# A change to a kernel

A Trainium2 kernel in raw Bass. Each change is traced through the code before it is run; then its result is given, and at the end why.

## The inputs

From the reference program:

~~~python
D_MODEL = 1024
BATCH = 1
SEQ = 256
DEPTH = 1
HEAD_DIM = 64
DILATED_GROUPS = ((128, 1), (512, 4), (2048, 16))
N_DIL = len(DILATED_GROUPS)
HEADS_PER_GROUP = 8
N_ATTN_HEADS = N_DIL * HEADS_PER_GROUP
ATTN_WIDTH = N_ATTN_HEADS * HEAD_DIM
ATTN_OUT_WIDTH = HEADS_PER_GROUP * HEAD_DIM
ATTN_BLOCK = 128
N_REL_BUCKETS = 32
REL_MAX_DISTANCE = 2048
D_INNER = 2 * D_MODEL
SSM_HEAD_DIM = 64
N_SSM_HEADS = D_INNER // SSM_HEAD_DIM
N_SSM_GROUPS = 4
HEADS_PER_SSM_GROUP = N_SSM_HEADS // N_SSM_GROUPS
D_STATE = 128
CONV_WIDTH = 4
SSD_CHUNK = 128
XBC_WIDTH = D_INNER + 2 * N_SSM_GROUPS * D_STATE
N_BRANCHES = 2
D_FF = -(-8 * D_MODEL // (3 * 256)) * 256
IN_PROJ_WIDTH = 3 * ATTN_WIDTH + D_INNER + XBC_WIDTH + N_SSM_HEADS + N_BRANCHES * D_MODEL
EPS = 1e-6
DEPTH_2 = 4
GRID_W = 64
CTX_LEN = 256
N_MIXERS = 3
D_FF_2 = 4 * D_MODEL
GLA_HEADS = 4
GLA_KEY_DIM = D_MODEL // 2
GLA_VAL_DIM = D_MODEL
GLA_DK = GLA_KEY_DIM // GLA_HEADS
GLA_DV = GLA_VAL_DIM // GLA_HEADS
def setup_inputs(seed=0):
    out = dict(first_inputs(seed))
    for name, value in second_inputs(seed + 1).items():
        if name != "x":
            out[name + "_2"] = value
    return out
def setup_inputs(seed=0):
    import zlib
    import numpy as np
    out = dict(_drawn_inputs(seed))
    spreads = {}
    factors = {'norm1_w': 2.782,
     'conv_b': 3.427,
     'ssm_norm_w': 4.72,
     'norm2_w': 3.795,
     'g_norm_mix_2': 5.091,
     'g_norm_mlp_2': 3.401,
     'gla_b_g_2': 4.261,
     'gla_g_head_2': 8.0,
     'conv_b_pw1_2': 43.289,
     'conv_b_dw_2': 37.326,
     'conv_ln_g_2': 43.538,
     'conv_ln_b_2': 178.795,
     'conv_b_pw2_2': 64.0,
     'attn_g_q_2': 28.379,
     'attn_g_k_2': 25.991,
     'd_skip': 2.9}
    for name, (base, spread) in spreads.items():
        noise = np.random.default_rng([zlib.crc32(name.encode()), seed]).standard_normal(out[name].shape)
        drawn = base * np.exp(spread * noise) if base else spread * noise
        out[name] = __import__('jax').numpy.asarray(drawn.astype(out[name].dtype))
    for name, factor in factors.items():
        out[name] = (out[name] * factor).astype(out[name].dtype)
    return out
~~~

## The kernel

This version passes the check below. Parts that the changes do not touch are left out, as marked.

~~~python
from contextlib import ExitStack
import numpy as np
import concourse.bass as bass
from concourse import mybir
F32 = mybir.dt.float32
F32R = mybir.dt.float32r
ALU = mybir.AluOpType
ACT = mybir.ActivationFunctionType
AX = mybir.AxisListType
P = 128
D = 1024
KC = D // P
S = 256
T2 = 2 * S
# ... lines 15 to 21 left out
HD = 64
GROUP_HEADS = 8
DILATIONS = (1, 4, 16)
NG = len(DILATIONS)
# ... lines 26 to 39 left out
GH = 4
DV = 256
GCH = 64
# ... lines 43 to 53 left out
VEC, NVEC = layout([
# ... lines 55 to 59 left out
CST, NCST = layout([("ident", P), ("ones", P), ("tri", P), ("blocks", P), ("causal", GCH), ("anticausal", GCH),
# ... lines 61 to 107 left out
class Role:
    def __init__(self, eng, sems):
        self.eng, self.sems, self.n = eng, sems, {}
    def value(self, key):
        return self.n.get(key, 0)
    def next(self, name, k=1, key=None):
        key = key or "w " + name
        self.n[key] = self.n.get(key, 0) + k
        return self.sems[name], self.value(key)
    def made(self, name, k=1):
        self.n["m " + name] = self.n.get("m " + name, 0) + k
        return self.sems[name], k
    def answered(self, made, taken):
        return self.sems[taken], self.value("m " + made)
    def own(self, name):
        return self.sems[name], self.value("m " + name)
SEMS = (["raw_loaded%d" % i for i in range(RAW)] + [
    "first_loaded", "params_loaded", "tables_loaded", "x_loaded", "ctx_loaded", "first_summed", "rel_table", "rel_stored", "rel_loaded0", "rel_loaded1", "wg2_loaded",
    "rope_loaded", "result_ready", "stored",
    "cond_ready", "mod_ready", "mod_taken", "mod_rows", "mod_rows_taken", "hi_ready", "lo_ready", "chunk_ready", "chunk_taken", "part_ready", "part_hi", "part_lo",
    "dve_step", "act_step", "norm_input", "square_ready", "square_summed", "sum_ready", "stat_read", "rstd_ready",
    "gate_ready", "rel_rows", "cin_ready", "conv_ready", "xbc_ready",
    "scores_ready", "piece_ready", "fill_taken", "z_sig", "z_gated", "logits_taken", "neg_max", "exp_ready", "recip_ready", "probs_ready", "turned_ready",
    "turned_taken", "values_ready",
    "y_gated", "gates_used", "dt_abs", "dt_log", "dta_ready", "sums_ready", "xs_turned", "xs_taken", "b_turned", "b_taken",
    "toend_in", "toend_exp", "toend_ready", "state_ready", "state_taken", "cb_ready", "cb_taken",
    "spread_ready", "gap_ready", "decay_ready", "spread_exp", "mix_ready", "y_ready", "y_taken",
    "zg_ready", "z_ready", "zlog_ready", "cum_ready", "expb_ready", "gaps_ready", "kd_exp", "kd_ready",
# ... lines 136 to 142 stand in the diff
        u.extend((what, k) for k in range(n))
    run("q", 6)
    run("k", 6)
    run("v", 6)
# ... lines 147 to 218 left out
def place(nc, ctx):
    b = Buffers()
    def sb(stack, name, shape, dt=F32):
        return stack.enter_context(nc.sbuf_tensor(name, shape, dt))
    b.vec = sb(ctx, "vec", [P, NVEC])
    b.cst = sb(ctx, "cst", [P, NCST])
# ... lines 225 to 228 left out
    b.part = [sb(ctx, f"part{i}", [P, T2]) for i in range(4)]
# ... lines 230 to 234 left out
    b.sg = [sb(ctx, f"sg{i}", [P, T2]) for i in range(2)]
    b.small = sb(ctx, "small", [P, 64])
# ... lines 237 to 243 left out
            b.bias = [sb(st, "bias", [P, 2 * NG, S])[:], b.x[:, 0:2 * NG, S:T2]]
# ... lines 245 to 271 left out
    with ExitStack() as st:
# ... lines 273 to 278 left out
        two = lambda name, shape: [[sb(st, f"{name}{i}{j}", shape) for j in range(2)] for i in range(2)]
# ... lines 280 to 282 left out
        b.gs2 = [[b.sg[i][:, j * DV:(j + 1) * DV] for j in range(2)] for i in range(2)]
# ... lines 284 to 288 left out
        b.tapw = [sb(st, f"tapw{i}", [P, 4 * n, 32]) for i, n in enumerate(TAP_GROUPS)]
    with ExitStack() as st:
        b.rope = sb(st, "rope", [P, P + 2 * S])
        b.aqk = sb(st, "aqk", [P, 12, T2])
# ... lines 293 to 299 stand in the diff
PIECES = ((0, 2, 7, 0), (1, 0, 6, 0), (0, 0, 4, 0), (1, 1, 6, S), (0, 1, 4, S), (1, 2, 7, S))
# ... lines 301 to 309 stand in the diff
def chunks_of(n):
    return [j for j in range(2 * KC) if parts_by(n - 1) < 4 * (j + 1) <= parts_by(n)]
def gates_of(b, n):
    if n < 4:
        return b.x[:, 2 * n:2 * n + 2, S:T2]
    if n < 6:
        return b.sg[n - 4][:].rearrange("p (a t) -> p a t", t=S)
# ... lines 317 to 325 left out
        return [b.silu[:, KC - 1 - n, :] for n in range(5)]
    return [a[:] for a in b.part] + [b.rstd[:]]
def join_bank(k):
    return 4 if k < KC - 2 else k - (KC - 2)
# ... lines 330 to 335 stand in the diff
    sp.dma_start(b.x[:, :, 0:S], dram["x"][:, :, 0:S]).then_inc(R.sems["x_loaded"], 16)
    sp.dma_start(b.cst[:, o:o + w], dram["cst"][:, o:o + w]).then_inc(R.sems["first_loaded"], 16)
    sp.dma_start(b.vec[:, 0:KC], dram["vec"][:, 0:KC]).then_inc(R.sems["first_loaded"], 16)
    wall, ring = dram["wall"], dram["ring"]
    split, plain, at = places(ring)
    for pos in range(len(ring)):
# ... lines 342 to 349 left out
        if pos == 1:
            sp.dma_start(b.vec[:, KC:NVEC], dram["vec"][:, KC:NVEC]).then_inc(R.sems["params_loaded"], 16)
            sp.dma_start(b.cst[:, 0:o], dram["cst"][:, 0:o]).then_inc(R.sems["params_loaded"], 16)
            sp.dma_start(b.cst[:, o + w:NCST], dram["cst"][:, o + w:NCST]).then_inc(R.sems["params_loaded"], 16)
# ... lines 354 to 362 left out
def products(nc, b, R, pe, ring):
    mm = nc.tensor.matmul
    g = {"chunks": 0, "unit": 0, "norms": 0, "mods": 0}
    split, plain, at = places(ring)
    bank = b.bank
    cst = lambda name: b.cst[:, CST[name][0]:CST[name][0] + CST[name][1]]
    ident, ones, tri = cst("ident"), cst("ones"), cst("tri")
    def three(out, w, x, first, last):
        (wh, wl), (xh, xl) = w, x
        mm(out, wh, xh, start=first, stop=False)
        mm(out, wh, xl, start=False, stop=False)
        return mm(out, wl, xh, start=False, stop=last)
    def unit(x, t, kc=KC, k0=0, tokens_out=False, fresh=False, single=False,
# ... lines 376 to 378 left out
        for c in range(1 if single else 2):
# ... lines 380 to 389 left out
            else:
                tiles = t // P // 2
# ... lines 392 to 417 left out
        for _ in range(n):
# ... lines 419 to 450 left out
    def norm_sum(t, n=KC):
# ... lines 452 to 457 left out
        mm(bank[4][:, 0:t], ones, b.part[(n - 1) % 2][:, 0:t], start=False, stop=True).then_inc(*R.made("sum_ready"))
# ... lines 459 to 464 left out
    stage(6, b.xn1, S, fresh=True)
# ... lines 466 to 468 left out
    for gr in range(NG):
        last = mm(bank[(4, 6, 7)[gr]][0:GROUP_HEADS, 0:384], b.relb[:, gr * GROUP_HEADS:(gr + 1) * GROUP_HEADS],
                  b.rel[:, 0:384], start=True, stop=True)
    last.then_inc(*R.made("rel_rows"))
    stage(6, b.xn1, S)
    stage(6, b.xn1, S, tokens_out=True)
# ... lines 475 to 494 left out
        for _ in range(n):
            next(parts, None)
    def scores(n):
        j, qt = PAIRS[n]
        nk = P * (qt + 1)
        if n:
            pe.wait_ge(*R.next("logits_taken"))
        for odd, gr, o, col in PIECES:
            c, base = gr * 4 + j, HD * odd
            if (odd, gr) == (1, 2):
                pe.wait_ge(*R.own("piece_ready"))
            last = mm(bank[o][:, col:col + nk], b.qk[base:base + HD, c, qt * P:(qt + 1) * P],
                      b.qk[base:base + HD, 12 + c, 0:nk], start=True, stop=True)
# ... lines 508 to 511 left out
    def values(n):
        j, qt = PAIRS[n]
        pe.wait_ge(R.sems["turned_taken"], sum(len(turned_groups(q)) for _, q in PAIRS[:n + 1]))
        if qt == 0 and j:
            pe.wait_ge(R.sems["part_ready"], KC + j)
        tiles = [(gr, kt) for gr in range(NG) for kt in range(qt + 1)]
        for i, (gr, kt) in enumerate(tiles):
            for odd in range(2):
                base, col = HD * odd, (gr * GROUP_HEADS + 2 * j + odd) * HD
                last = mm(bank[5][base:base + HD, qt * P:(qt + 1) * P], b.v[:, kt, col:col + HD],
                          b.turned[:, odd * len(tiles) + i, :], start=(i == 0), stop=(i == len(tiles) - 1))
                if i == len(tiles) - 1:
                    last.then_inc(*R.made("values_ready"))
    def turn(n):
        j, qt = PAIRS[n]
        for group in turned_groups(qt):
            m = R.value("m turned_ready")
# ... lines 529 to 538 stand in the diff
    for n in range(len(PAIRS)):
        if n + 1 < len(PAIRS):
            scores(n + 1)
# ... lines 542 to 554 stand in the diff
    pe.wait_ge(R.sems["chunk_taken"], 2 * at["gates"])
    def turn_xs(n):
        ct, gr = n // SSM_G, n % SSM_G
        if n >= 2:
            pe.wait_ge(*R.next("xs_taken"))
        for c in range(4):
            last = nc.tensor.transpose(bank[4 + gr % 2][:, c * P:(c + 1) * P],
                                       b.xs[:, gr * 4 + c, ct * P:(ct + 1) * P], ident)
        last.then_inc(*R.made("xs_turned"))
    def cb(ct):
        for gr in range(SSM_G):
            last = mm(bank[4 * ct][:, gr * P:(gr + 1) * P], b.bc[:, gr, ct * P:(ct + 1) * P],
                      b.bc[:, SSM_G + gr, ct * P:(ct + 1) * P], start=True, stop=True)
        last.then_inc(*R.made("cb_ready"))
    def spread_sums(n):
        ct, quad = n // 8, n % 8
        for h in range(4):
            last = mm(bank[5 + n % 2][:, h * P:(h + 1) * P],
                      b.dt[:, 2, ct, quad * 4 + h:quad * 4 + h + 1].to_broadcast([P, P]), tri,
# ... lines 574 to 604 left out
        last = mm(bank[6][:, ct * 64 + 32:ct * 64 + 64], ones, b.dt[:, 2, ct, :], start=True, stop=True)
    last.then_inc(*R.made("sums_ready"))
    for gr in range(SSM_G):
        last = nc.tensor.transpose(bank[7][:, gr * P:(gr + 1) * P], b.bc[:, gr, 0:P], ident)
# ... lines 609 to 615 left out
    for gr in range(SSM_G):
# ... lines 617 to 638 left out
    stage(1, b.big, S, fresh=True)
    group_sum(3)
    stage(3, b.big, S)
    stage(4, b.big, S, k0=KC, fresh=True)
    stage(4, b.big, S, fresh=True)
    norm_sum(S)
    for p, n in enumerate((8, 8, 6)):
        stage(n, b.xn1, S, fresh=(p == 0))
        stage(4, b.big, S, kc=n, fresh=True)
# ... lines 648 to 683 left out
        stage(1, b.xn, T2, fresh=True, single=True)
        pe.wait_ge(R.sems["chunk_taken"], 2 * at[("gla_qk", i // 3)])
        stage(4, b.xn, T2, beside=first_gates)
        stage(4, b.xn, T2, tokens_out=True, beside=first_weights)
        for _ in slow_unit(b.xn, t):
# ... lines 689 to 750 left out
    def conv():
# ... lines 752 to 774 left out
        stage(8, b.xn, T2, fresh=True, between=join_before, beside=depthwise_before)
# ... lines 776 to 781 left out
        mm(bank[5][:, :], ones, b.dw[:, KC - 1, :], start=False, stop=True).then_inc(*R.made("mean_ready"))
# ... lines 783 to 788 left out
        stage(4, b.xn, T2, fresh=True)
    def attention():
        def head_sums(u):
            for n, c in enumerate(HEADS_OF_BLOCK[u]):
                pe.wait_ge(*R.next("head_squares"))
                if u:
                    pe.wait_ge(*R.next("qstat_read"))
                mm(bank[4 + n][:, :], cst("blocks"), b.part[n][:, :], start=True, stop=True) \
                    .then_inc(*R.made("heads_summed"))
        def rotate(u):
            if u == 0:
                pe.wait_ge(R.sems["rope_loaded"], 16)
            for n, c in enumerate(HEADS_OF_BLOCK[u]):
                pe.wait_ge(*R.next("qn_ready"))
                if u:
                    pe.wait_ge(*R.next("rot_taken"))
                mm(bank[6 + n][:, 0:S], b.rope[:, 0:P], b.aqk[:, c, 0:S], start=True, stop=True) \
                    .then_inc(*R.made("rot_ready"))
# ... lines 807 to 811 left out
        def scores(n):
            j, qt = PAIR_STEPS[n]
            keys = slice(0, T2) if qt < 2 else slice(S, T2)
            if n >= 2:
                pe.wait_ge(*R.next("exp_ready", 2))
            for odd in range(2):
                base = HD * odd
                mm(bank[SCORE_BANKS[n % 2][odd]][:, 0:keys.stop - keys.start],
                   b.aqk[base:base + HD, j, qt * P:(qt + 1) * P],
# ... lines 821 to 845 stand in the diff
        stage(1, b.xn, T2, tokens_out=True, beside=lambda k: heads_before(2))
        stage(4, b.xn, T2, beside=lambda k: heads_before(3 + k))
        pe.wait_ge(R.sems["chunk_taken"], 2 * at["att_out"])
        scores(0)
        head_sums(6)
        rotate(5)
        rotate(6)
        pe.wait_ge(*R.next("rot_taken", 2))
# ... lines 854 to 868 stand in the diff
        if i == LAYERS - 1:
            norm_sum(t)
            return
# ... lines 872 to 888 left out
def splits_and_functions(nc, b, R, act, ring):
    fn = nc.scalar.activation
    g = {"unit": 0, "taken": 0, "part": 0}
    blocks, plain, at = places(ring)
    bank = b.bank
    def tables():
        nc.scalar.preload_act_table_set("natural_log_exp_and_others")
    def split():
# ... lines 897 to 901 left out
        nc.scalar.copy(b.whi[u % SPL][:], b.raw[pos % RAW][:]).then_inc(*R.made("hi_ready"))
        g["unit"] += 1
    def part(dst, src=None, width=None, by_chunk=None):
        if by_chunk is None:
            act.wait_ge(*R.next("part_ready"))
        else:
            act.wait_ge(R.sems["chunk_taken"], by_chunk)
        src = b.part[g["part"] % 4][:, 0:width] if src is None else src
        nc.scalar.copy(dst, src).then_inc(*R.made("part_hi"))
        g["part"] += 1
    def chunk():
        act.wait_ge(*R.next("chunk_ready", 1, "evac"))
    def room():
        act.wait_ge(R.sems["chunk_taken"], R.value("evac") + (-2))
# ... lines 916 to 930 left out
    def squares(src, t, n=KC):
        act.wait_ge(*R.next("norm_input"))
        act.wait_ge(R.sems["part_lo"], R.value("m part_hi"))
        for c in range(n):
            square(c, src(c), t)
    def taken_squares(t):
        def body(k):
            for c in range(2):
                R.n["evac"] += 1
                act.wait_ge(R.sems["chunk_taken"], R.value("evac"))
# ... lines 941 to 946 left out
    def rstd_of(t, width):
        act.wait_ge(*R.next("sum_ready"))
        fn(b.rstd[:, 0:t], bank[4][:, 0:t], ACT.Ln, bias=b.small[:, 63:64], scale=1.0 / width) \
            .then_inc(*R.made("stat_read"))
        act.wait_ge(*R.own("stat_read"))
        fn(b.rstd[:, 0:t], b.rstd[:, 0:t], ACT.Exp, scale=-0.5).then_inc(*R.made("rstd_ready"))
# ... lines 953 to 968 left out
    cv = VEC["c"][0]
    fn(b.small[:, 0:16], b.vec[:, cv:cv + 16], ACT.Sigmoid).then_inc(*R.made("gate_ready"))
    stage(18)
# ... lines 972 to 977 stand in the diff
        split()
        act.wait_ge(*R.next("neg_max"))
# ... lines 980 to 998 stand in the diff
        if k < 8:
            if k >= 4:
                act.wait_ge(*R.next("z_gated"))
# ... lines 1002 to 1005 left out
        for c in range(2):
            n, w, bias = 2 * (k % 2) + c, VEC["conv_w"][0] + 4 * (2 * k + c) + 3, VEC["conv_b"][0] + 2 * k + c
            chunk()
            nc.scalar.copy(b.cin[n][:, 3:3 + S], bank_of(c)[:, 0:S])
            fn(b.cacc[n][:], bank_of(c)[:, 0:S], ACT.Identity, scale=b.vec[:, w:w + 1], bias=b.vec[:, bias:bias + 1]) \
# ... lines 1011 to 1013 left out
    def conv_gates(k):
        for c in range(2):
            act.wait_ge(*R.next("conv_ready"))
            fn(b.sg[c][:, (k % 2) * S:(k % 2 + 1) * S], b.cacc[2 * (k % 2) + c][:], ACT.Sigmoid) \
# ... lines 1018 to 1024 left out
    fn(b.dt[:, 7, 0, :], b.vec[:, al:al + SSM_HEADS], ACT.Exp).then_inc(*R.made("act_step"))
    ab = b.dt[:, 1, :, :]
    fn(ab, ab, ACT.Exp, scale=-1.0).then_inc(*R.made("act_step"))
    act.wait_ge(*R.own("act_step"))
    fn(ab, ab, ACT.Ln, bias=1.0).then_inc(*R.made("dt_log"))
    def gate_column(j):
        chunk()
        nc.scalar.copy(gates_of(b, j // 2)[:, j % 2, :], bank[2 + j % 2][:, 0:S]).then_inc(*R.made("fill_taken"))
        if j % 2 and j < 15:
            split()
    def decays_of(n):
# ... lines 1036 to 1039 left out
        for h in range(4):
            head = quad * 4 + h
            last = fn(b.gap[n % 2][:, h, :], bank[5 + n % 2][:, h * P:(h + 1) * P], ACT.Relu, scale=-1.0,
                      bias=b.dt[:, 4, ct, head:head + 1])
# ... lines 1044 to 1047 left out
        fn(b.gap[n % 2][:], b.gap[n % 2][:], ACT.Exp, scale=-1.0).then_inc(*R.made("decay_ready"))
# ... lines 1049 to 1053 left out
    def group_rstd(gr):
        r = b.rstd[:, (gr % 2) * S:(gr % 2 + 1) * S]
        act.wait_ge(*R.next("sum_ready"))
        fn(r, bank[7][:, 0:S], ACT.Ln, bias=b.small[:, 63:64], scale=4.0 / DI).then_inc(*R.made("stat_read"))
        act.wait_ge(*R.own("stat_read"))
        fn(r, r, ACT.Exp, scale=-0.5).then_inc(*R.made("rstd_ready"))
    def group_halves(gr):
        act.wait_ge(*R.next("part_ready", 4))
        nc.scalar.copy(b.big[0][:, 4 * gr:4 * gr + 4, :], b.xs[:, 4 * gr:4 * gr + 4, :]).then_inc(*R.made("part_hi", 4))
# ... lines 1063 to 1066 left out
    fn(b.dt[:, 6, 0, :], b.dt[:, 6, 0, :], ACT.Exp).then_inc(*R.made("toend_exp"))
# ... lines 1068 to 1101 left out
    for n in (8, 8, 6):
        def ffn(k):
            chunk()
            room()
            fn(b.sg[0][:, 0:S], bank_of(0)[:, 0:S], ACT.Sigmoid).then_inc(*R.made("gate_ready"))
# ... lines 1107 to 1111 left out
    def operand_parts(i, which, t):
        for c in range(KC):
            act.wait_ge(*R.next("part_ready"))
            p = b.part[g["part"] % 4]
            for s in range(t // S):
                o, sc, sh = s * S, 2 * (which * KC + c) + s, 2 * (3 * which * KC + c) + s
                fn(p[:, o:o + S], p[:, o:o + S], ACT.Identity, scale=b.modg[i % 2][:, sc:sc + 1],
                   bias=b.mod[i % 2][:, sh:sh + 1]).then_inc(*R.made("act_step"))
# ... lines 1120 to 1129 left out
    def gla(i, t):
# ... lines 1131 to 1150 left out
        def output_norm(h, half):
            act.wait_ge(*R.next("o_ready"))
            at = 4 * h + 2 * half
            for tt in range(2):
                fn(b.modrow[:], bank[6 + half][:, tt * DV:(tt + 1) * DV], ACT.Square,
                   accum_out=b.small[:, at + tt:at + tt + 1]).then_inc(*R.made("act_step"))
# ... lines 1157 to 1165 left out
        def gated_parts(c, n, waits):
            for fc in range(c, c + n):
                act.wait_ge(*R.next("ot_taken", waits if fc == c else 1))
                nc.scalar.copy(b.xn[0][:, fc, 0:t], b.silu[:, fc, 0:t]).then_inc(*R.made("part_hi"))
# ... lines 1170 to 1213 left out
    def conv():
        def glu(k):
# ... lines 1216 to 1221 left out
            fn(b.sg[0][:], bank_of(1)[:], ACT.Sigmoid, bias=b.vec[:, bg:bg + 1]).then_inc(*R.made("gate_ready"))
            if k:
                strips(k - 1)
        def strips(k):
            act.wait_ge(*R.next("strips_ready"))
            for r in range(4):
                nc.scalar.copy(b.strip[r][:], bank[4 + r][:]).then_inc(*R.made("strips_taken"))
# ... lines 1229 to 1237 left out
        fn(b.nmean[:], bank[5][:], ACT.Copy, scale=1.0 / D).then_inc(*R.made("mean_taken"))
        act.wait_ge(R.sems["part_lo"], R.value("m part_hi"))
# ... lines 1240 to 1246 left out
        for c in range(KC):
            act.wait_ge(*R.next("ln_ready"))
            if c >= 4:
                act.wait_ge(R.sems["part_lo"], R.value("m part_hi") + (-3))
            src = b.part[g["part"] % 4]
            fn(src[:], b.dw[:, c, :], ACT.Silu, bias=b.vec[:, VEC["ln_b"][0] + c:VEC["ln_b"][0] + c + 1]) \
                .then_inc(*R.made("act_step"))
            act.wait_ge(*R.own("act_step"))
            nc.scalar.copy(b.xn[0][:, c, :], src[:]).then_inc(*R.made("part_hi"))
            g["part"] += 1
        stage(4, taken_squares(T2))
    def attention():
        def head_rstd(u):
            for n, c in enumerate(HEADS_OF_BLOCK[u]):
                act.wait_ge(*R.next("heads_summed"))
                if u:
                    act.wait_ge(*R.next("qn_ready"))
                fn(b.sg[n][:], bank[4 + n][:], ACT.Ln, bias=b.small[:, 63:64], scale=1.0 / HD) \
                    .then_inc(*R.made("qstat_read"))
                act.wait_ge(*R.own("qstat_read"))
                fn(b.sg[n][:], b.sg[n][:], ACT.Exp, scale=-0.5).then_inc(*R.made("rstd_ready"))
        def head_squares(u):
            if u:
                head_rstd(u - 1)
            for n, c in enumerate(HEADS_OF_BLOCK[u]):
                R.n["evac"] += 1
                act.wait_ge(R.sems["chunk_taken"], R.value("evac"))
                fn(b.part[n][:], b.aqk[:, c, :], ACT.Square).then_inc(*R.made("head_squares"))
# ... lines 1275 to 1303 stand in the diff
    for i in range(LAYERS):
        t = S if i == LAYERS - 1 else T2
        if i == 0:
            act.wait_ge(R.sems["ctx_loaded"], 16)
# ... lines 1308 to 1319 left out
        def hidden(k):
            for c in range(2):
                chunk()
                room()
                fn(b.sg[c][:, 0:t], bank_of(c)[:, 0:t], ACT.Relu).then_inc(*R.made("gate_ready"))
            for c in range(2):
                n = R.value("evac") + (c - 1)
# ... lines 1327 to 1330 left out
def halves_and_mixes(nc, b, R, pool, ring, dram):
# ... lines 1332 to 1334 left out
    def part(hi, lo, src=None, width=None):
        pool.wait_ge(*R.next("part_hi"))
        src = b.part[g["part"] % 4][:, 0:width] if src is None else src
        tt(lo, src, hi, ALU.subtract).then_inc(*R.made("part_lo"))
        g["part"] += 1
# ... lines 1340 to 1360 left out
    for j in range(GROUP_HEADS // 2):
# ... lines 1362 to 1364 left out
        pool.dma_start(b.bias[j % 2], window).then_inc(R.sems[f"rel_loaded{j % 2}"], 16)
# ... lines 1366 to 1377 left out
    for i in range(LAYERS):
# ... lines 1379 to 1386 left out
        elif i % 3 == 1:
            for k in range(KC):
                n = 4 * TAP_GROUPS[k]
                o, w = CST["stripe"][0], VEC["dw_w"][0] + k * TAPS
                tt(b.tapw[k][:], b.cst[:, o:o + 32].unsqueeze(1).to_broadcast([P, n, 32]),
                   b.vec[:, w:w + n].unsqueeze(2).to_broadcast([P, n, 32]), ALU.mult).then_inc(*R.made("tapw_ready"))
# ... lines 1393 to 1409 left out
def vectors(nc, b, R, dve, ring):
    ttn, sct, stt, cp = nc.vector.tensor_tensor, nc.vector.tensor_scalar, nc.vector.scalar_tensor_tensor, \
# ... lines 1412 to 1414 left out
    bank = b.bank
# ... lines 1416 to 1420 left out
    def cst(name):
# ... lines 1422 to 1434 left out
    def part(width):
        if g["part"] >= 4:
            dve.wait_ge(*R.next("part_lo"))
        g["part"] += 1
        return b.part[(g["part"] - 1) % 4][:, 0:width]
# ... lines 1440 to 1446 left out
    def stage(n, body, last=False):
# ... lines 1448 to 1459 left out
    def take_rows(bank_of_rows):
# ... lines 1461 to 1464 left out
        cp(b.modrow[:], bank_of_rows[:, 0:UC]).then_inc(*R.made("mod_rows_taken"))
# ... lines 1466 to 1480 left out
    def take_to(buf, t, off=0, reverse=False, scale=None):
        def body(k):
            for c in range(2):
# ... lines 1484 to 1488 left out
                if scale is None:
                    cp(dst, src).then_inc(*R.made("chunk_taken"))
                else:
                    sct(dst, src, scale, None, ALU.mult).then_inc(*R.made("chunk_taken"))
        return body
    def x_ready():
        cp(b.small[:, 62:63], b.small[:, 63:64]).then_inc(*R.made("norm_input"))
    def settle():
        step(cp(b.small[:, 61:62], b.small[:, 63:64]))
    def norm1(name, dst=None):
        dve.wait_ge(*R.next("rstd_ready"))
        for c in range(KC):
            if name == "norm1" and c == 4:
                split()
            if dst is None:
                stt(part(S), b.x[:, c, 0:S], vec(name, c), b.rstd[:, 0:S], ALU.mult, ALU.mult) \
                    .then_inc(*R.made("part_ready"))
# ... lines 1506 to 1515 left out
    ttn(b.cond[:, :, 0:2], vec("c", 0, 16).rearrange("p (k s) -> p k s", s=2),
        b.small[:, 0:16].rearrange("p (k s) -> p k s", s=2), ALU.mult).then_inc(*R.made("cond_ready"))
    stage(6, take_to(b.qk, S, reverse=True))
    dve.wait_ge(*R.next("rel_rows"))
    for gr in range(NG):
        last = ttn(b.reltab[:, gr, :], bank[(4, 6, 7)[gr]][0:GROUP_HEADS, 0:384],
                   b.rel[0:GROUP_HEADS, 384 * (gr + 1):384 * (gr + 2)], ALU.add)
    last.then_inc(*R.made("rel_table"))
    stage(6, take_to(b.qk, S, off=12))
    def take_v(k):
        for c in range(2):
            chunk()
            dst = b.v[:, c, k * UC:(k + 1) * UC] if isinstance(k, int) else b.v[:, c, bass.ds(k * UC, UC)]
            cp(dst, bank_of(c)[:, 0:UC]).then_inc(*R.made("chunk_taken"))
    stage(6, take_v)
    def front(n):
        j, qt = PAIRS[n]
        nk, o, col = P * (qt + 1), P - P * qt, 2 * (n % 2)
        L, bias = b.logits[n % 2], b.bias[j % 2].rearrange("p (o g) k -> p o g k", o=2)
        dve.wait_ge(*R.next("scores_ready", 2))
        if qt == 0:
            dve.wait_ge(*R.next(f"rel_loaded{j % 2}", 16))
        for odd in range(2):
            stt(L[:, odd, 0:2, 0:nk], bank[4 + 2 * odd][:].rearrange("p (g k) -> p g k", g=2)[:, :, 0:nk], HD ** -0.5,
                bias[:, odd, 0:2, o:o + nk], ALU.mult, ALU.add).then_inc(*R.made("dve_step"))
        stt(L[:, :, 2, 0:nk], bank[7][:].rearrange("p (o k) -> p o k", o=2)[:, :, 0:nk], HD ** -0.5,
            bias[:, :, 2, o:o + nk], ALU.mult, ALU.add).then_inc(*R.made("logits_taken"))
        dve.wait_ge(*R.own("dve_step"))
        dve.wait_ge(*R.own("logits_taken"))
        for odd in range(2):
            nc.vector.tensor_reduce(b.small[:, 16 + col + odd:17 + col + odd], L[:, odd, :, 0:nk], AX.XY, ALU.max) \
                .then_inc(*R.made("dve_step"))
        dve.wait_ge(*R.own("dve_step"))
        sct(b.small[:, 20 + col:22 + col], b.small[:, 16 + col:18 + col], -1.0, None, ALU.mult) \
# ... lines 1550 to 1566 stand in the diff
        for group in turned_groups(qt):
            m = R.value("w turned_ready")
            dve.wait_ge(*R.next("turned_ready"))
            cp(b.turned[:, at_tile:at_tile + len(group), :],
               bank[m % 2][:, 0:len(group) * P].rearrange("p (a t) -> p a t", t=P)).then_inc(*R.made("turned_taken"))
            at_tile += len(group)
        if n >= 2 and qt == 0:
            pair(j - 1)
        g["taken"] += 1
    pair(GROUP_HEADS // 2 - 1)
    R.next("values_ready", 2 * len(PAIRS))
    R.n["w chunk_ready"] += 16
    dve.wait_ge(R.sems["fill_taken"], 16)
    cp(b.small[:, 62:63], b.small[:, 63:64]).then_inc(*R.made("chunk_taken", 16))
# ... lines 1581 to 1583 left out
    def conv4(k):
        for tap in range(3):
            for c in range(2):
# ... lines 1587 to 1590 left out
                elif tap == 1:
                    dve.wait_ge(R.sems["chunk_taken"], R.value("m chunk_taken") + (c - 1))
                else:
                    dve.wait_ge(R.sems["dve_step"], R.value("m dve_step") + (c - 1))
# ... lines 1595 to 1599 left out
    def conv_out(k):
# ... lines 1601 to 1604 left out
        if k < 8:
            dve.wait_ge(*R.next("z_sig"))
            z = b.z[:, 2 * k:2 * k + 2, :]
            ttn(z, z, b.part[k % 4][:].rearrange("p (a t) -> p a t", t=S), ALU.mult).then_inc(*R.made("z_gated"))
# ... lines 1609 to 1622 left out
        last = stt(b.dt[:, 2, ct, :], b.dt[:, 3, ct, :], -1.0, b.dt[:, 7, 0, :], ALU.mult, ALU.mult)
    last.then_inc(*R.made("dta_ready"))
    def take_xs(n):
        ct, gr = n // SSM_G, n % SSM_G
# ... lines 1627 to 1631 left out
    def cb(ct):
        dve.wait_ge(*R.next("cb_ready"))
        ttn(b.cbm[:], bank[4 * ct][:].rearrange("p (g t) -> p g t", g=4),
            cst("tri").unsqueeze(1).to_broadcast([P, 4, P]), ALU.mult).then_inc(*R.made("cb_taken"))
# ... lines 1636 to 1639 left out
        last = cp(b.dt[:, 4 + s, :, :], bank[6][:, 0:128].rearrange("p (c s h) -> p s c h", c=2, s=2)[:, s, :, :])
        step(last)
    ttn(b.dt[:, 6, 0, :], b.dt[:, 5, 0, :], b.dt[:, 4, 0, :], ALU.subtract).then_inc(*R.made("toend_in"))
    split()
    dve.wait_ge(*R.next("b_turned"))
    cp(b.bt[:].rearrange("p g t -> p (g t)"), bank[7][:]).then_inc(*R.made("b_taken"))
# ... lines 1646 to 1651 left out
    for gr in range(SSM_G):
# ... lines 1653 to 1657 left out
        cp(b.state1[:, gr, :], bank[4 + gr % 2][:]).then_inc(*R.made("state_taken"))
    split()
    def mix(n):
        ct, gr = n // 8, n % 8 // 2
        dve.wait_ge(*R.next("decay_ready"))
        last = ttn(b.gap[n % 2][:], b.gap[n % 2][:], b.cbm[:, gr:gr + 1, :].to_broadcast([P, 4, P]), ALU.mult)
# ... lines 1664 to 1667 left out
    def take_y(n):
# ... lines 1669 to 1677 left out
        ttn(y, y, b.z[:, 2 * quad:2 * quad + 2, ct * P:(ct + 1) * P], ALU.mult).then_inc(*R.made("y_gated"))
# ... lines 1679 to 1688 left out
        for _ in range(4):
# ... lines 1690 to 1711 left out
    for gr in (2, 3):
# ... lines 1713 to 1761 left out
    def norm_mod(i, which, t):
# ... lines 1763 to 1765 left out
        for _ in range(2 if ahead else 0):
# ... lines 1767 to 1772 left out
        first = g["part"]
# ... lines 1774 to 1792 left out
    def gla(i, t):
# ... lines 1794 to 1802 left out
        def sum_gates(h, d):
# ... lines 1804 to 1806 left out
            way = lambda a: a if d == 0 else a[:, ::-1]
# ... lines 1808 to 1840 left out
        def scale_output(h, half):
            dve.wait_ge(*R.next("osq_ready"))
            for tt in (2 * half, 2 * half + 1):
                col = 32 + 4 * h + tt
# ... lines 1845 to 1860 left out
        def qk(k):
            for c in range(2):
                chunk()
                ch = 2 * k + c
                scale = (D // 2 // GH) ** -0.5 if k < 2 else 1.0
# ... lines 1866 to 1936 left out
    def conv(i):
# ... lines 1938 to 1941 left out
        def glu(k):
# ... lines 1943 to 1947 left out
            stt(u, bank_of(0)[:].rearrange("p (s t) -> p s t", s=2), vec("pw1_b", k),
                b.sg[0][:].rearrange("p (s t) -> p s t", s=2), ALU.add, ALU.mult).then_inc(*R.made("chunk_taken", 2))
# ... lines 1950 to 1959 left out
        def own_taps(k):
# ... lines 1961 to 1966 left out
            ttn(b.dw[:, k, :], bank[join_bank(k)][:], b.dw[:, k, :], ALU.add).then_inc(*R.made("dw_ready"))
# ... lines 1968 to 1971 left out
        for c in range(KC):
            ttn(b.dw[:, c, :], b.dw[:, c, :], b.nmean[:], ALU.subtract).then_inc(*R.made("centred"))
        dve.wait_ge(*R.own("centred"))
        dve.wait_ge(*R.next("rstd_ready"))
        def second_half(c):
            dve.wait_ge(R.sems["part_hi"], first + c + 1)
            ttn(b.xn[1][:, c, :], b.part[(first + c) % 4][:], b.xn[0][:, c, :], ALU.subtract).then_inc(*R.made("part_lo"))
            in_place()
        first = g["part"]
# ... lines 1981 to 1995 left out
    def attention(i):
        cos, sin = b.rope[:, P:P + S], b.rope[:, P + S:P + 2 * S]
        def scale_heads(u):
            for n, c in enumerate(HEADS_OF_BLOCK[u]):
                dve.wait_ge(*R.next("rstd_ready"))
                stt(b.aqk[:, c, :], b.aqk[:, c, :], vec("g_q" if c < 8 else "g_k"), b.sg[n][:], ALU.mult,
                    ALU.mult).then_inc(*R.made("qn_ready"))
        def take_rotated(u):
            for n, c in enumerate(HEADS_OF_BLOCK[u]):
                dve.wait_ge(*R.next("rot_ready"))
                ttn(b.part[2][:, 0:S], bank[6 + n][:, 0:S], sin, ALU.mult).then_inc(*R.made("dve_step"))
                step(ttn(b.part[2][:, S:T2], b.aqk[:, c, 0:S], cos, ALU.mult))
                ttn(b.aqk[:, c, 0:S], b.part[2][:, 0:S], b.part[2][:, S:T2], ALU.add).then_inc(*R.made("rot_taken"))
                dve.wait_ge(*R.own("rot_taken"))
        def take_heads(u):
            for n, ch in enumerate(HEADS_OF_BLOCK[u]):
                chunk()
                cp(b.aqk[:, ch, :], bank_of(n)[:]).then_inc(*R.made("chunk_taken"))
            if not HEADS_OF_BLOCK[u]:
                for c in range(2):
                    chunk()
                    cp(b.av[:, 2 * c:2 * c + 2, :], bank_of(c)[:].rearrange("p (a n) -> p a n", a=2)) \
# ... lines 2018 to 2025 left out
        def maxima(n):
            nk = T2 if PAIR_STEPS[n][1] < 2 else S
            dve.wait_ge(*R.next("scores_ready", 2))
            col = 2 * (n % 2)
            for odd in range(2):
                nc.vector.tensor_reduce(b.small[:, 16 + col + odd:17 + col + odd],
                                        bank[SCORE_BANKS[n % 2][odd]][:, 0:nk], AX.X, ALU.max) \
                    .then_inc(*R.made("dve_step"))
# ... lines 2034 to 2054 stand in the diff
        maxima(0)
        take_rotated(5)
# ... lines 2057 to 2069 stand in the diff
        pair(KC - 1)
        stage(4, add_gated(i, 2, T2))
    for i in range(LAYERS):
        t = S if i == LAYERS - 1 else T2
# ... lines 2074 to 2081 left out
        def hidden(k):
            for c in range(2):
                chunk()
                dve.wait_ge(*R.next("gate_ready"))
                stt(part(t), bank_of(c)[:, 0:t], 0.0, b.sg[c][:, 0:t], ALU.max, ALU.mult) \
# ... lines 2087 to 2090 left out
    cp(b.small[:, 60:61], b.small[:, 63:64]).then_inc(*R.made("result_ready"))
def program(nc, x, vec, cst, rel, relb, wall, wg2, rope, out):
    ring = unit_plan()
    reltab = nc.dram_tensor("relative_offsets", [GROUP_HEADS, NG, 384], F32, kind="Internal").ap()
    dram = {"x": x, "vec": vec, "cst": cst, "rel": rel, "relb": relb, "wall": wall, "wg2": wg2, "rope": rope,
            "out": out, "reltab": reltab, "ring": ring}
    with ExitStack() as ctx:
        b = place(nc, ctx)
        sems = {n: ctx.enter_context(nc.semaphore(n)) for n in SEMS}
        block = ctx.enter_context(nc.Block())
        @block.sync
        def _(sp):
            loads(nc, b, dram, Role(nc.sync, sems), sp)
        @block.tensor
        def _(pe):
            products(nc, b, Role(nc.tensor, sems), pe, ring)
        @block.scalar
        def _(act):
            splits_and_functions(nc, b, Role(nc.scalar, sems), act, ring)
        @block.gpsimd
        def _(pool):
            halves_and_mixes(nc, b, Role(nc.gpsimd, sems), pool, ring, dram)
        @block.vector
        def _(dve):
            vectors(nc, b, Role(nc.vector, sems), dve, ring)
def lay_out(a):
# ... lines 2117 to 2221 left out
    cst, rel, rope = constants()
# ... lines 2223 to 2235 left out
~~~

## The check

Each version is built for the chip and then run in the instruction-level simulator with its race detector on. The run must end, and the outputs must be finite and agree with the reference within bounds. A version can fail by a data race, a semaphore race, a deadlock, NaN or inf, wrong values, a read of memory that it has not written, or a refusal by the build. The simulator fills memory that was never written with NaN and refuses most reads of bytes that still belong to an earlier tile. The race detector takes semaphore waits and drains, with what follows from them, as order. Queue order serves between TensorE's matmuls and transposes, except in the row-tile case below; on another engine it does not order a compute instruction's write after an earlier compute instruction's read, whatever the distance. It also counts as data races, when nothing orders them, two engines on one PSUM bank and 32-partition quadrant, reads included; two matmuls from different row tiles of one tiling mode into one bank and quadrant; and two Pool instructions in which different Q7 cores both read or both write the same 16 partitions, the cores being counted from each operand's start partition. A wait on an engine's compute instruction covers its earlier compute instructions. Most reads of SBUF or PSUM bytes last written under another tensor's name are refused, padding included.

## Change 1, to the kernel above

~~~diff
--- before.py
+++ after.py
@@ -136,7 +136,7 @@
     "kdt_ready", "kdt_taken", "att_ready", "att_taken", "s_ready", "s_taken", "o_ready", "o_taken", "osq_ready",
     "ot_ready", "ot_taken", "tapw_ready", "strips_ready", "strips_taken", "strips_joined",
     "dw_based", "dw_ready", "mean_summed", "mean_ready", "mean_taken", "centred", "ln_ready",
-    "diag_ready", "head_squares", "heads_summed", "qstat_read", "qn_ready", "rot_ready", "rot_taken"])
+    "norm_ready", "norm_copied", "head_squares", "heads_summed", "qstat_read", "qn_ready", "rot_ready", "rot_taken"])
 def unit_plan():
     u = []
     def run(what, n):
@@ -293,7 +293,6 @@
         b.av = sb(st, "av", [P, 4, UC])
         b.prob = [[sb(st, f"prob{i}{j}", [P, T2]) for j in range(2)] for i in range(2)]
         b.pt = [[sb(st, f"pt{i}{j}", [P, 4, P]) for j in range(2)] for i in range(2)]
-        b.diag = [[sb(st, f"diag{i}{j}", [P, P]) for j in range(2)] for i in range(2)]
     b.bank = [ctx.enter_context(nc.psum_tensor(f"bank{i}", [P, 512], F32)) for i in range(8)]
     return b
 PAIRS = [(j, qt) for j in range(GROUP_HEADS // 2) for qt in range(2)]
@@ -301,9 +300,9 @@
 def turned_groups(qt):
     tiles = [(odd, gr, kt) for odd in range(2) for gr in range(NG) for kt in range(qt + 1)]
     return [tiles[n:n + 4] for n in range(0, len(tiles), 4)]
-def diagonal_of(b, n, odd):
-    o = P * (2 * (n % 2) + odd)
-    return b.sg[0][:, o:o + P]
+def inverses_of(b, j, first, tiles):
+    o = first + 2 * tiles * (j % 2)
+    return b.small[:, o:o + 2 * tiles].rearrange("p (q o) -> p q o", o=2)
 PREAMBLE_PARTS = 22
 def parts_by(n):
     return PREAMBLE_PARTS + (n + 1) * (8 * KC - PREAMBLE_PARTS) // 16
@@ -330,6 +329,15 @@
 HEADS_OF_BLOCK = ((8, 9), (10, 11), (), (0, 1), (2, 3), (4, 5), (6, 7))
 PAIR_STEPS = [(j, qt) for j in range(QH // 2) for qt in (0, 2, 1, 3)]
 SCORE_BANKS, TURNED_BANKS, VALUE_BANKS = ((0, 1), (6, 7)), (4, 5), (2, 3)
+def turns_by(n):
+    return 3 * ((n + 1) // 2) + 2 * ((n + 1) % 2)
+def turned_exps(b, n, odd):
+    return b.pt[0][odd][:, :, :] if n % 2 == 0 else b.pt[1][0][:, 2 * odd:2 * odd + 2, :]
+def normaliser_of(b):
+    return b.pt[1][1][:].rearrange("p a t -> p (a t)")
+def sums_of(b, j):
+    o = 48 * (j % 2)
+    return b.small[:, o:o + 8].rearrange("p (q o) -> p q o", o=2)
 def loads(nc, b, dram, R, sp):
     o, w = CST["ones"]
     assert VEC["norm1"] == (0, KC)
@@ -529,10 +537,19 @@
             if m >= 2:
                 pe.wait_ge(R.sems["turned_taken"], m - 1)
             for i, (odd, gr, kt) in enumerate(group):
-                pe.wait_ge(R.sems["diag_ready"], 2 * n + odd + 1)
-                last = mm(bank[m % 2][:, i * P:(i + 1) * P], b.logits[n % 2][:, odd, gr, kt * P:(kt + 1) * P],
-                          diagonal_of(b, n, odd), start=True, stop=True)
+                pe.wait_ge(R.sems["exp_ready"], 2 * n + odd + 1)
+                last = nc.tensor.transpose(bank[m % 2][:, i * P:(i + 1) * P],
+                                           b.logits[n % 2][:, odd, gr, kt * P:(kt + 1) * P], ident)
             last.then_inc(*R.made("turned_ready"))
+    def spread_inverses(out, inverses):
+        for qt in range(inverses.shape[1]):
+            for odd in range(2):
+                last = mm(out[odd * HD:(odd + 1) * HD, qt * P:(qt + 1) * P],
+                          inverses[:, qt, odd:odd + 1].to_broadcast([P, HD]), ident, start=True, stop=True)
+        last.then_inc(*R.made("norm_ready"))
+    def normaliser(j):
+        pe.wait_ge(R.sems["recip_ready"], 2 * j + 2)
+        spread_inverses(bank[5][:, S:T2], inverses_of(b, j, 32, 2))
     parts = beside(0)
     scores(0)
     go_on(parts, 2)
@@ -542,13 +559,16 @@
         go_on(parts, 3)
         if n:
             values(n - 1)
+            if n % 2 == 0:
+                normaliser(n // 2 - 1)
         go_on(parts, 2)
         turn(n)
         go_on(parts, 3)
     assert next(parts, None) is None
     values(len(PAIRS) - 1)
+    normaliser(GROUP_HEADS // 2 - 1)
     R.next("turned_taken", R.value("m turned_ready"))
-    R.next("diag_ready", 2 * len(PAIRS))
+    R.next("recip_ready", len(PAIRS))
     stage(4, b.ao, S, kc=4, fresh=True)
     stage(12, b.xn1, S)
     stage(1, b.xn1, S, tokens_out=True)
@@ -821,25 +841,33 @@
                    b.aqk[base:base + HD, 8 + j // 2, keys], start=True, stop=True).then_inc(*R.made("scores_ready"))
         def turn(n):
             tiles = 4 if PAIR_STEPS[n][1] < 2 else 2
+            if n:
+                pe.wait_ge(R.sems["turned_taken"], turned_before + turns_by(n - 1) - (tiles == 2))
             for odd in range(2):
-                pe.wait_ge(*R.next("diag_ready"))
-                if n:
-                    pe.wait_ge(*R.next("turned_taken"))
+                pe.wait_ge(R.sems["exp_ready"], exps_before + 2 * n + odd + 1)
+                if odd and n and n % 4 == 0:
+                    pe.wait_ge(R.sems["norm_copied"], norms_before + n // 4)
+                out = bank[TURNED_BANKS[odd if tiles == 4 else 0]]
+                o = odd * S if tiles == 2 else 0
                 for i in range(tiles):
-                    last = mm(bank[TURNED_BANKS[odd]][:, i * P:(i + 1) * P],
-                              b.prob[n % 2][odd][:, i * P:(i + 1) * P], b.diag[n % 2][odd][:], start=True, stop=True)
-                last.then_inc(*R.made("turned_ready"))
+                    last = nc.tensor.transpose(out[:, o + i * P:o + (i + 1) * P],
+                                               b.prob[n % 2][odd][:, i * P:(i + 1) * P], ident)
+                if odd or tiles == 4:
+                    last.then_inc(*R.made("turned_ready"))
+        def normaliser(j):
+            pe.wait_ge(R.sems["recip_ready"], recips_before + j + 1)
+            spread_inverses(bank[TURNED_BANKS[1]], inverses_of(b, j, 32, 4))
         def values(n):
             j, qt = PAIR_STEPS[n]
             tiles = range(4) if qt < 2 else range(2, 4)
-            pe.wait_ge(R.sems["turned_taken"], turned_before + 2 * (n + 1))
+            pe.wait_ge(R.sems["turned_taken"], turned_before + turns_by(n))
             if n % 4 == 0 and j >= 2:
                 pe.wait_ge(R.sems["part_lo"], parts_before + j - 1)
             for i, kt in enumerate(tiles):
                 for odd in range(2):
                     base = HD * odd
                     last = mm(bank[VALUE_BANKS[j % 2]][base:base + HD, qt * P:(qt + 1) * P],
-                              b.av[:, kt, (j // 2) * HD:(j // 2 + 1) * HD], b.pt[n % 2][odd][:, i, :],
+                              b.av[:, kt, (j // 2) * HD:(j // 2 + 1) * HD], turned_exps(b, n, odd)[:, i, :],
                               start=(i == 0), stop=(i == len(tiles) - 1))
             last.then_inc(*R.made("values_ready"))
         stage(2, b.xn, T2, fresh=True, beside=heads_before)
@@ -854,15 +882,16 @@
         scores(1)
         pe.wait_ge(*R.next("qstat_read", 2))
         turned_before, parts_before = R.value("w turned_taken"), R.value("w part_lo")
-        R.next("exp_ready", 2 * GROUP_HEADS)
+        recips_before, norms_before = R.value("w recip_ready"), GROUP_HEADS // 2
+        exps_before = R.next("exp_ready", 2 * GROUP_HEADS)[1]
         for n in range(len(PAIR_STEPS)):
             if n + 2 < len(PAIR_STEPS):
                 scores(n + 2)
             turn(n)
             if n:
                 values(n - 1)
-        R.next("turned_taken", 2)
-        R.next("exp_ready", 4)
+            if n % 4 == 3:
+                normaliser(n // 4)
         values(len(PAIR_STEPS) - 1)
         stage(4, b.xn, T2, fresh=True)
     def gap_sum(i, t, m):
@@ -972,6 +1001,9 @@
     def z_column(c):
         chunk()
         nc.scalar.copy(b.z[:, 2 * (g["taken"] - at["z"]) + c, :], bank[2 + c][:, 0:S]).then_inc(*R.made("fill_taken"))
+    def copy_normaliser():
+        act.wait_ge(*R.next("norm_ready"))
+        nc.scalar.copy(b.sg[0][:, 0:S], bank[5][:, S:T2]).then_inc(*R.made("norm_copied"))
     tables()
     for n, (j, qt) in enumerate(PAIRS):
         nk = P * (qt + 1)
@@ -980,19 +1012,17 @@
         for odd in range(2):
             col = 2 * (n % 2) + odd
             L = b.logits[n % 2][:, odd, :, 0:nk]
-            fn(L, L, ACT.Exp, bias=b.small[:, 20 + col:21 + col], accum_out=b.small[:, 24 + col:25 + col]) \
+            fn(L, L, ACT.Exp, bias=b.small[:, 20 + col:21 + col],
+               accum_out=b.small[:, 24 + col:25 + col]) \
                 .then_inc(*R.made("exp_ready"))
         z_column(0)
-        act.wait_ge(*R.next("recip_ready"))
-        o = CST["ident"][0]
-        for odd in range(2):
-            col = 28 + 2 * (n % 2) + odd
-            fn(diagonal_of(b, n, odd), b.cst[:, o:o + P], ACT.Copy, scale=b.small[:, col:col + 1]) \
-                .then_inc(*R.made("diag_ready"))
+        if n and qt == 0:
+            copy_normaliser()
         z_column(1)
         g["taken"] += 1
         if n >= 3 and n % 2:
             part(b.ao[0][:, n // 2 - 1, :], width=S)
+    copy_normaliser()
     part(b.ao[0][:, 3, :], width=S)
     stage(4)
     def conv_in(k):
@@ -1275,29 +1305,28 @@
             if not HEADS_OF_BLOCK[u]:
                 R.n["evac"] += 2
         def exponent(n):
-            nk = T2 if PAIR_STEPS[n][1] < 2 else S
+            j, qt = PAIR_STEPS[n]
+            nk = T2 if qt < 2 else S
             act.wait_ge(*R.next("neg_max"))
             for odd in range(2):
                 col = 2 * (n % 2) + odd
                 fn(b.prob[n % 2][odd][:, 0:nk], bank[SCORE_BANKS[n % 2][odd]][:, 0:nk], ACT.Exp,
                    bias=b.small[:, 20 + col:21 + col], scale=HD ** -0.5,
-                   accum_out=b.small[:, 24 + col:25 + col]).then_inc(*R.made("exp_ready"))
-        def diagonal(n):
-            act.wait_ge(*R.next("recip_ready"))
-            o = CST["ident"][0]
-            for odd in range(2):
-                col = 28 + 2 * (n % 2) + odd
-                fn(b.diag[n % 2][odd][:], b.cst[:, o:o + P], ACT.Copy, scale=b.small[:, col:col + 1]) \
-                    .then_inc(*R.made("diag_ready"))
+                   accum_out=sums_of(b, j)[:, qt, odd:odd + 1]).then_inc(*R.made("exp_ready"))
+        def copy_normaliser():
+            act.wait_ge(*R.next("norm_ready"))
+            nc.scalar.copy(normaliser_of(b), bank[TURNED_BANKS[1]][:]).then_inc(*R.made("norm_copied"))
         stage(2, head_squares)
         stage(1, lambda k: head_squares(2))
         stage(4, lambda k: head_squares(3 + k))
         head_rstd(6)
         for n in range(len(PAIR_STEPS)):
             exponent(n)
-            diagonal(n)
+            if n and n % 4 == 0:
+                copy_normaliser()
             if n >= 5 and n % 4 == 1:
                 part(b.xn[0][:, n // 4 - 1, :], width=T2)
+        copy_normaliser()
         part(b.xn[0][:, KC - 1, :], width=T2)
         R.next("qn_ready", 2)
         stage(4, taken_squares(T2))
@@ -1550,17 +1579,19 @@
             .then_inc(*R.made("neg_max"))
     def pair(c):
         dve.wait_ge(R.sems["values_ready"], 4 * (c + 1))
-        cp(part(S).rearrange("p (a t) -> p a t", t=P),
-           bank[5][:, 0:S].rearrange("p (a t) -> p a t", t=P)[:, :, ::-1]).then_inc(*R.made("part_ready"))
+        dve.wait_ge(*R.next("norm_copied"))
+        way = lambda a: a.rearrange("p (a t) -> p a t", t=P)[:, :, ::-1]
+        ttn(part(S).rearrange("p (a t) -> p a t", t=P), way(bank[5][:, 0:S]), way(b.sg[0][:, 0:S]), ALU.mult) \
+            .then_inc(*R.made("part_ready"))
     front(0)
     for n, (j, qt) in enumerate(PAIRS):
         col = 2 * (n % 2)
-        dve.wait_ge(*R.next("exp_ready", 2))
-        nc.vector.reciprocal(b.small[:, 28 + col:30 + col], b.small[:, 24 + col:26 + col]) \
-            .then_inc(*R.made("recip_ready"))
         if n + 1 < len(PAIRS):
             front(n + 1)
         split()
+        dve.wait_ge(*R.next("exp_ready", 2))
+        nc.vector.reciprocal(inverses_of(b, j, 32, 2)[:, qt, :], b.small[:, 24 + col:26 + col]) \
+            .then_inc(*R.made("recip_ready"))
         if n:
             dve.wait_ge(R.sems["values_ready"], 2 * n)
         at_tile = 0
@@ -2034,21 +2065,19 @@
             dve.wait_ge(*R.own("dve_step"))
             sct(b.small[:, 20 + col:22 + col], b.small[:, 16 + col:18 + col], -(HD ** -0.5), None, ALU.mult) \
                 .then_inc(*R.made("neg_max"))
-        def inverse(n):
-            col = 2 * (n % 2)
-            dve.wait_ge(*R.next("exp_ready", 2))
-            nc.vector.reciprocal(b.small[:, 28 + col:30 + col], b.small[:, 24 + col:26 + col]) \
-                .then_inc(*R.made("recip_ready"))
+        def inverse(j):
+            dve.wait_ge(*R.next("exp_ready", 8))
+            nc.vector.reciprocal(inverses_of(b, j, 32, 4), sums_of(b, j)).then_inc(*R.made("recip_ready"))
         def take_turned(n):
             nt = 4 if PAIR_STEPS[n][1] < 2 else 2
-            for odd in range(2):
+            for odd in range(2 if nt == 4 else 1):
                 dve.wait_ge(*R.next("turned_ready"))
-                cp(b.pt[n % 2][odd][:, 0:nt, :],
-                   bank[TURNED_BANKS[odd]][:, 0:nt * P].rearrange("p (a t) -> p a t", t=P)) \
+                cp(b.pt[n % 2][odd][:, :, :], bank[TURNED_BANKS[odd]][:].rearrange("p (a t) -> p a t", t=P)) \
                     .then_inc(*R.made("turned_taken"))
         def pair(j):
             dve.wait_ge(*R.next("values_ready", 4))
-            cp(part(T2), bank[VALUE_BANKS[j % 2]][:]).then_inc(*R.made("part_ready"))
+            dve.wait_ge(*R.next("norm_copied"))
+            ttn(part(T2), bank[VALUE_BANKS[j % 2]][:], normaliser_of(b), ALU.mult).then_inc(*R.made("part_ready"))
         stage(2, take_heads)
         stage(1, lambda k: take_heads(2))
         stage(4, lambda k: take_heads(3 + k))
@@ -2057,13 +2086,12 @@
         scale_heads(6)
         take_rotated(6)
         for n in range(len(PAIR_STEPS)):
-            if n == 0:
-                inverse(0)
             if n + 1 < len(PAIR_STEPS):
                 maxima(n + 1)
             if n:
                 take_turned(n - 1)
-                inverse(n)
+            if n % 4 == 3:
+                inverse(n // 4)
             if n >= 5 and n % 4 == 1:
                 pair(n // 4 - 1)
         take_turned(len(PAIR_STEPS) - 1)
~~~

### Trace

1. Hunks, in order.
 - SEMS: "diag_ready" goes; "norm_ready" and "norm_copied" arrive.
 - `place`: `diag` buffers dropped.
 - `diagonal_of` becomes `inverses_of`, columns of `b.small`.
 - New helpers `turns_by`, `turned_exps` (pt[0][0], pt[0][1], pt[1][0]), `normaliser_of` (pt[1][1]) and `sums_of` (small 0..7 or 48..55).
 - PE, first attention: `turn` transposes raw exponentials; `normaliser` writes bank 5, columns S:T2.
 - PE, second attention: `turn` waits on absolute counts, two-tile steps share bank 4, and `normaliser` writes bank 5.
 - ACT, both: diagonals removed, `copy_normaliser` added (to sg[0] and to pt[1][1]).
 - DVE, first: reciprocal moved after `front(n + 1)`; `pair` multiplies by sg[0].
 - DVE, second: one `inverse(j)` per four steps, a whole-bank `take_turned`, and a multiplying `pair`.

2. Columns of `small`. In the first attention `inverses_of(b, j, 32, 2)` covers 32..35 or 36..39, next to maxima at 16..23 and sums at 24..27. In the second, `inverses_of(b, j, 32, 4)` covers 32..39 or 40..47, and sums lie at 0..7 or 48..55. All are inside 64 and disjoint from 60..63. Column view "(q o)" with `[:, qt, odd]` gives o + 2*qt + odd, consistent between accumulator, reciprocal and PE.

3. New PE operands. `inverses[:, qt, odd:odd + 1].to_broadcast([P, HD])` is the stationary operand and `ident` the moving one, so row h, column t holds inverse[t], the right scale for values laid out [head dim, query]. Output bases 0 and 64 match those of `values`. The DVE multiplies each have one PSUM input and one SBUF input; the Trainium skill's PSUM page limits VectorE to one PSUM tensor input, which holds here.

4. First attention, bank 5. Does ACT's read of S:T2 collide with PE's next values? `values(2)` has qt 0 and j 1, so it waits `part_ready` KC+1, which `pair(0)` raises after `norm_copied`. PE cannot write bank 5 before ACT has read it. `normaliser(0)` runs after `values(1)` in PE order, and its `start=True` clears bits of groups already complete. `pair(0)` waits both values_ready 4 and norm_copied 1, so DVE and ACT do not read bank 5 together.

5. First attention, reuse. For sg[0], ACT's second copy waits norm_ready 2, after PE's recip_ready 4, raised in DVE trip 3; `pair(0)` ran in trip 2, so that read is covered. For logits, `front(n + 1)` overwrites what `turn(n - 1)` read, and DVE took `turn(n - 1)` in the previous trip. For sums, `exp(n)` follows neg_max(n), made in DVE trip n-1 after reciprocal(n-2). At the end, recip_ready 8 meets `normaliser(3)`, and ACT makes its copies at n = 2, 4, 6 and after the loop, four in all.

6. Second attention, counts. `turns_by(0..3)` = 2, 3, 5, 6, matching two takes on even steps and one on odd. `turn(1)` needs turned_before + 2 - 1: the take of bank 4 suffices. `norms_before` = 4 matches step 5. `exps_before` accounts for 16 first-attention exponents. `scores(2)` waits exps_before + 2, which is exponent(0). Eight normalisers, eight inverses, eight copies (n = 4..28 and one after) and eight pairs agree.

7. Bank 5 in the second attention. `normaliser(0)` waits recip from `inverse(0)` in DVE trip 3, after `take_turned(2)` emptied bank 5. `turn(4)`, odd half, waits norm_copied 5. No circular wait appears: ACT reaches the copy after exponent(4), whose neg_max comes from `maxima(4)`, issued in DVE trip 3 ahead of `inverse(0)`, with `scores(4)` issued in PE trip 2.

8. The removed blocks' waits. The old ACT loop ran `exponent(n)` then `diagonal(n)`, which waited `recip_ready`. The old DVE trip n ran `take_turned(n - 1)` and then `inverse(n)`. So old `exponent(2)` followed `diagonal(1)`, after `inverse(1)`, after `take_turned(0)`, after `turn(0)`. That chain protected `b.prob[n % 2]`. Does another chain replace it?

9. Trip by trip, new code. PE n = 0: `scores(2)`, then `turn(0)`, which reads prob[0][0] and prob[0][1]. DVE n = 0: `maxima(1)` only. DVE n = 1: `maxima(2)` first, raising neg_max for step 2, then `take_turned(0)`. ACT: `exponent(0)`, `exponent(1)`, then `exponent(2)`, which writes prob[0][0] and prob[0][1].
 The only wait in `exponent(2)` is `act.wait_ge(*R.next("neg_max"))`. It covers DVE through `maxima(2)`, which waited `scores_ready` for `scores(2)`. On PE, `scores(2)` stands before `turn(0)`, so its increment says nothing about those transposes. `copy_normaliser` first runs at n = 4 and `part` at n = 5, both too late. The tail of `maxima` and all of `exponent` are printed, and neither has another wait on PE.

10. Could the reverse hold, with `turn(0)` ordered before by its own waits? `turn(0)` waits exp_ready for exponent(0) only, after which PE reads prob[0] while ACT is free to go on to `exponent(2)`. Nothing orders that read before the write. Should ACT get ahead, step 0 would also use step 2's exponentials.

11. A middle trip and the last. `exponent(4)` against `turn(2)`: neg_max(4) comes in DVE trip 3 before `take_turned(2)`, so it is open again. `exponent(6)` against `turn(4)`: ACT's `part` at n = 5 waits `pair(0)`, which follows `take_turned(4)`, so that one is covered. `exponent(31)` against `turn(29)`: `part` came at n = 29, after `take_turned(28)` only, and neg_max(31) precedes `take_turned(29)`; open. The gap is therefore structural.

12. Remaining reuse. pt[1][1] is rewritten after norm_ready of the next j, which follows `inverse(j + 1)` and hence `pair(j)`. `sums_of` is reused two pairs on, after neg_max issued behind the earlier `inverse`. Both close.

13. Weighing: the unordered read and write of `prob` at step 2 exists on every schedule, because the removed diagonal's wait was its only order. Every other printed access closes, apart from the later trips of step 11. The forecast is a data race between PE's transposes of `b.prob[0]` in `turn(0)` and ACT's `exponent(2)`.

Verdict before the run: it fails with a data race (chance of passing: 4 in 100).

### Result

The version failed with a data race.

~~~text
RaceCondition: Single-core race (core 0)
WRITE(prob00) without proper synchronization with prior op READ(prob00) which is PE instruction #11731, but this WRITE is only synchronized with PE instructions through #11729.
Prior Instruction I-13881 :  PE Matmult out=[dt.float32@bank4_set+128:[[512, 128], [1, 128]]] in=[dt.float32@cst_set:[[1186, 128], [1, 128]], dt.float32@prob00_set+128:[[512, 128], [1, 128]]] start_tensor_calc=True stop_tensor_calc=True is_transpose=True tile_size=(128, 128) tile_position=(0, 0) 
Current Instruction I-22069 : ACT Activation wait:S[neg_max]>=11 out=[dt.float32@prob00_set:[[512, 128], [1, 512]], dt.float32@small_set+2:[[64, 128], [1, 1]]] in=[dt.float32@bank0_set:[[512, 128], [1, 512]], dt.float32@small_set+20:[[64, 128], [1, 1]], 0.125, 0] func=ActivationFunctionType.Exp  update:S[exp_ready]++1
~~~

## Trying a fix

Step 9 found this. The WRITE is `exponent(2)` on ACT: eight first-attention `neg_max` plus three give its wait of 11. The READ, PE #11731, is a `turn(0)` transpose of prob00. Putting `take_turned(n - 1)` before `maxima(n + 1)` also covers step 11's later trips.

~~~diff
--- before.py
+++ after.py
@@ -2087,8 +2087,8 @@
         take_rotated(6)
         for n in range(len(PAIR_STEPS)):
+            if n:
+                take_turned(n - 1)
             if n + 1 < len(PAIR_STEPS):
                 maxima(n + 1)
-            if n:
-                take_turned(n - 1)
             if n % 4 == 3:
                 inverse(n // 4)
~~~

`neg_max` for step n + 1 now follows the takes of `turn(n - 1)`, the last reader of the `prob` pair that `exponent(n + 1)` writes. No count changes. A circular wait is the risk, but `turn(n - 1)` needs only `exponent(n - 1)`, earlier takes and, at step 4, a copy whose inputs come from trip 3. A pass is likely, unless the first race hid another in left-out lines. Chance of passing: 88 in 100.

The patched version passed the check.

The run confirms that the swap of `take_turned(n - 1)` and `maxima(n + 1)` clears the race and adds no deadlock; the patched version was not run on a chip. It cures the fault, but gives up `maxima` running ahead of the takes, more order than a wait on the transposes alone. The forecast's "at step 4" is too narrow: `n % 4 == 0` makes `turn(n)` wait for a copy at 4, 8, ..., 28. Its "needs only" also leaves out waits of the PE work queued before a `turn`: `values(8)`, for one, stands before `turn(10)` and waits `part_lo` for the part of `pair(0)`, which DVE issues in trip 5, so no circle follows.

## Why change 1 failed

The deciding rule is that a write after another engine's read needs a wait. It is in the message and in the Trainium skill's architecture page, which calls unsynchronised access to one memory a real hazard. Before the change, `diagonal(1)` on ACT waited for `inverse(1)`, issued on DVE behind `take_turned(0)`. A chip is exposed too; whether its timing would hit the window is not run.

The trace in hindsight. Step 9 decided it, and step 8 had named the deleted wait. The counts hold on recounting: `turns_by` gives 2, 3, 5, 6; the copies are at n = 4, 8, ..., 28 and one after; `exponent(4)` and `exponent(31)` are open and `exponent(6)` is covered by `part` at n = 5. The pass of the patched version settles, for the checker, the doubts closed in steps 4 to 7 and 12 on bank 5, `sg[0]`, `pt[1][1]` and the columns of `small`, with the takes issued before the maxima. The trace named no second fault apart from later trips of the same gap, which the new order on DVE covers.

To carry over. When a block is deleted from one engine's loop, list which buffer reuse its waits ordered, and check that a remaining wait covers the last reader of each reused buffer. A wait on work issued before that reader does not.
